# A change to a kernel

A Trainium2 kernel in Tile. Each change is traced through the code before it is run; then its result is given, and at the end why.

## The reference

~~~python
import math
import jax, jax.numpy as jnp
from jax import lax
import numpy as np
D_MODEL = 2048
BATCH = 1
SEQ = 256
DEPTH = 1
N_HEADS = 16
QK_NOPE_DIM = 128
ROPE_DIM = 64
V_HEAD_DIM = 128
Q_LORA_RANK = 512
KV_LORA_RANK = 512
MLA_WIDTH = N_HEADS * V_HEAD_DIM
CONV_WIDTH = D_MODEL
CONV_K = 3
ROPE_THETA = 10000.0
RMS_EPS = 1e-6
BLOCK_Q = 128
IN_SPLIT = [
    Q_LORA_RANK,
    KV_LORA_RANK,
    ROPE_DIM,
    MLA_WIDTH,
    CONV_WIDTH,
    CONV_WIDTH,
    CONV_WIDTH,
    CONV_WIDTH,
    D_MODEL,
    D_MODEL,
]
IN_TOTAL = sum(IN_SPLIT)
kernel_name = "hybrid_mla_shortconv_gated_merge"
def _rmsnorm(x, g):
    xf = x.astype(jnp.float32)
    r = lax.rsqrt(jnp.mean(xf * xf, axis=-1, keepdims=True) + RMS_EPS)
    return (xf * r * g.astype(jnp.float32)).astype(x.dtype)
def _rope_tables(positions):
    inv_freq = ROPE_THETA ** (-jnp.arange(0, ROPE_DIM, 2, dtype=jnp.float32) / ROPE_DIM)
    ang = positions.astype(jnp.float32)[..., None] * inv_freq
    return jnp.cos(ang), jnp.sin(ang)
def _apply_rope(x, cos, sin):
    xf = x.astype(jnp.float32)
    x1, x2 = jnp.split(xf, 2, axis=-1)
    out = jnp.concatenate([x1 * cos - x2 * sin, x1 * sin + x2 * cos], axis=-1)
    return out.astype(x.dtype)
def _causal_mla_attention(q_nope, q_rope, k_nope, k_rope, v):
    b, s, h, _ = q_nope.shape
    nb = s // BLOCK_Q
    scale = 1.0 / math.sqrt(QK_NOPE_DIM + ROPE_DIM)
    qn_blocks = q_nope.reshape(b, nb, BLOCK_Q, h, QK_NOPE_DIM).transpose(1, 0, 2, 3, 4)
    qr_blocks = q_rope.reshape(b, nb, BLOCK_Q, h, ROPE_DIM).transpose(1, 0, 2, 3, 4)
    key_pos = jnp.arange(s, dtype=jnp.int32)
    def one_block(args):
        qn, qr, blk = args
        sc = (jnp.einsum('bqhd,bkhd->bhqk', qn, k_nope)
              + jnp.einsum('bqhr,bkr->bhqk', qr, k_rope)).astype(jnp.float32) * scale
        q_pos = blk * BLOCK_Q + jnp.arange(BLOCK_Q, dtype=jnp.int32)
        mask = key_pos[None, :] <= q_pos[:, None]
        sc = jnp.where(mask[None, None], sc, -jnp.inf)
        p = jax.nn.softmax(sc, axis=-1).astype(v.dtype)
        return jnp.einsum('bhqk,bkhd->bqhd', p, v)
    out = lax.map(one_block, (qn_blocks, qr_blocks, jnp.arange(nb, dtype=jnp.int32)))
    return out.transpose(1, 0, 2, 3, 4).reshape(b, s, h, V_HEAD_DIM)
def setup_inputs(seed: int = 0) -> dict:
    key = jax.random.key(seed)
    ks = jax.random.split(key, 16)
    f32 = jnp.float32
    def w(k, shape, fan_in):
        return jax.random.normal(k, shape, f32) * (fan_in ** -0.5)
    def gain(k, n):
        return 1.0 + 0.02 * jax.random.normal(k, (n,), f32)
    x = jax.random.normal(ks[0], (BATCH, SEQ, D_MODEL), f32)
    start = jax.random.randint(ks[1], (BATCH, 1), 0, 1024, dtype=jnp.int32)
    positions = start + jnp.arange(SEQ, dtype=jnp.int32)[None, :]
    return {
        "x": x,
        "positions": positions,
        "pre_norm_g": gain(ks[2], D_MODEL),
        "w_in": w(ks[3], (D_MODEL, IN_TOTAL), D_MODEL),
        "q_a_norm_g": gain(ks[4], Q_LORA_RANK),
        "w_q_b": w(ks[5], (Q_LORA_RANK, N_HEADS * (QK_NOPE_DIM + ROPE_DIM)), Q_LORA_RANK),
        "kv_a_norm_g": gain(ks[6], KV_LORA_RANK),
        "w_kv_b": w(ks[7], (KV_LORA_RANK, N_HEADS * (QK_NOPE_DIM + V_HEAD_DIM)), KV_LORA_RANK),
        "conv_w": w(ks[8], (CONV_K, CONV_WIDTH), CONV_K),
        "w_o_mla": w(ks[9], (MLA_WIDTH, D_MODEL), MLA_WIDTH),
        "w_o_conv": w(ks[10], (CONV_WIDTH, D_MODEL), CONV_WIDTH),
        "w_out": w(ks[11], (D_MODEL, D_MODEL), D_MODEL),
        "post_norm_g": gain(ks[12], D_MODEL),
    }
def reference(x, positions, pre_norm_g, w_in, q_a_norm_g, w_q_b, kv_a_norm_g, w_kv_b,
              conv_w, w_o_mla, w_o_conv, w_out, post_norm_g):
    b, s, _ = x.shape
    cos, sin = _rope_tables(positions)
    for _layer in range(DEPTH):
        h = _rmsnorm(x, pre_norm_g)
        proj = jnp.einsum('bsd,de->bse', h, w_in)
        cuts = [int(c) for c in np.cumsum(IN_SPLIT)[:-1]]
        (q_a, c_kv, k_rope, z_mla, c_in, b_gate, c_gate, z_conv,
         g_mla, g_conv) = jnp.split(proj, cuts, axis=-1)
        q = jnp.einsum('bsr,re->bse', _rmsnorm(q_a, q_a_norm_g), w_q_b)
        q = q.reshape(b, s, N_HEADS, QK_NOPE_DIM + ROPE_DIM)
        q_nope, q_rope = q[..., :QK_NOPE_DIM], q[..., QK_NOPE_DIM:]
        kv = jnp.einsum('bsr,re->bse', _rmsnorm(c_kv, kv_a_norm_g), w_kv_b)
        kv = kv.reshape(b, s, N_HEADS, QK_NOPE_DIM + V_HEAD_DIM)
        k_nope, v = kv[..., :QK_NOPE_DIM], kv[..., QK_NOPE_DIM:]
        q_rope = _apply_rope(q_rope, cos[:, :, None, :], sin[:, :, None, :])
        k_rope = _apply_rope(k_rope, cos, sin)
        attn = _causal_mla_attention(q_nope, q_rope, k_nope, k_rope, v)
        attn = attn.reshape(b, s, MLA_WIDTH) * jax.nn.silu(z_mla)
        y_mla = jnp.einsum('bse,ed->bsd', attn, w_o_mla)
        u = c_gate * c_in
        u_pad = jnp.pad(u, ((0, 0), (CONV_K - 1, 0), (0, 0)))
        conv = sum(conv_w[k] * u_pad[:, k:k + s] for k in range(CONV_K))
        y_conv = jnp.einsum('bse,ed->bsd', b_gate * conv * jax.nn.silu(z_conv), w_o_conv)
        merged = jax.nn.sigmoid(g_mla) * y_mla + jax.nn.sigmoid(g_conv) * y_conv
        out = jnp.einsum('bsd,de->bse', merged, w_out)
        x = x + _rmsnorm(out, post_norm_g)
    return x
_drawn_inputs = setup_inputs
def setup_inputs(seed=0):
    import zlib
    import numpy as np
    out = dict(_drawn_inputs(seed))
    spreads = {}
    factors = {'q_a_norm_g': 8.0, 'kv_a_norm_g': 8.0, 'post_norm_g': 4.103}
    for name, (base, spread) in spreads.items():
        noise = np.random.default_rng([zlib.crc32(name.encode()), seed]).standard_normal(out[name].shape)
        drawn = base * np.exp(spread * noise) if base else spread * noise
        out[name] = __import__('jax').numpy.asarray(drawn.astype(out[name].dtype))
    for name, factor in factors.items():
        out[name] = (out[name] * factor).astype(out[name].dtype)
    return out
~~~

## The kernel

This version passes the check below. Parts that the changes do not touch are left out, as marked.

~~~python
import math
from contextlib import ExitStack
import numpy as np
import concourse.bass as bass
import concourse.tile as tile
from concourse import mybir
from concourse._compat import with_exitstack
from concourse.masks import make_causal_mask, make_identity
F32 = mybir.dt.float32
F32R = mybir.dt.float32r
I32 = mybir.dt.int32
AF = mybir.ActivationFunctionType
ALU = mybir.AluOpType
PSUM = bass.MemoryType.PSUM
P = 128
S = 256
NT = S // P
D = 2048
KD = D // P
H = 16
DN = 128
DR = 64
DV = 128
R = 512
KR = R // P
HG = 2
NG = H // HG
HV = 4
NV = H // HV
EPS = 1e-6
SCALE = 1.0 / math.sqrt(DN + DR)
MASKED = -3e38
UNIT = 2048
LINE = 32
HALF = UNIT // 2
SQ = S // 4
XW = S + R
PV = {}
# ... lines 39 to 45 left out
PV_N = _at
def _two_pi():
    from fractions import Fraction
    return Fraction("6.28318530717958647692528676655900576839433879875021164195")
def _parts_exact(bits, n):
    from fractions import Fraction
    x = _two_pi()
    out = []
    for _ in range(n):
        e = math.frexp(float(x))[1]
        q = Fraction(2) ** (e - bits)
        c = (x / q).__floor__() * q
        out.append(float(c))
        x -= c
    return out
FINE = _parts_exact(9, 7)
COARSE = _parts_exact(16, 3)
_terms = [(2.0**29 * c, 0, c) for c in FINE] + [(2.0**14 * c, 1, c) for c in FINE]
TERMS = [(w, c) for m, w, c in sorted(_terms, reverse=True) if m > 2.0**-29]
@with_exitstack
def tile_layer(ctx: ExitStack, tc: tile.TileContext, xw, w0, xb, x, pos, pvec, post_g, wc, wz, wcv, wkr, wqk, wqr, wv, cwr, wsq, xf, out):
    nc = tc.nc
    def matmul(*a, **kw):
        return tc.keep_in_program_order(nc.tensor.matmul(*a, **kw))
    const = ctx.enter_context(tc.tile_pool(name="const", bufs=1))
    top = ctx.enter_context(tc.tile_pool(name="top", bufs=1, side="right"))
    ssq = top.tile([P, NT, LINE // 2], F32, name="ssq")
    part = top.tile([P, LINE], F32, name="part")[:, :NT]
    row_s = [top.tile([P, LINE], F32, name=f"fss{t}")[:, :1] for t in range(NT)]
    row_r = [top.tile([P, LINE], F32, name=f"frr{t}")[:, :1] for t in range(NT)]
    ident = top.tile([P, P], F32, name="ident")
    top.tile([P, 184 - P], F32, name="top_pad")
    wpool = ctx.enter_context(tc.tile_pool(name="wpool", bufs=1))
    psum = ctx.enter_context(tc.tile_pool(name="psum", bufs=1, space=PSUM))
    dram = ctx.enter_context(tc.tile_pool(name="dram", bufs=1, space=bass.MemoryType.DRAM))
    plan = []
    def add(ap, width=UNIT):
        plan.append((ap, width))
        return len(plan) - 1
# ... lines 85 to 94 left out
    order = []
# ... lines 96 to 118 left out
    def load_raw(i):
        ap, w = plan[i]
        t = early.get(i)
        if t is None:
            t = wpool.tile([P, UNIT], F32, name=f"raw{i}", tag="raw", bufs=3)
# ... lines 124 to 140 left out
    def split_unit(i):
        t, w = raws.pop(i), plan[i][1]
        parts = []
        if i == u_kr:
            t = t[:, :w].rearrange("p (k c) -> p k c", k=KD)
            for h in range(2):
                both = wpool.tile([P, HALF], F32R, name=f"whi{i}_{h}", tag="whi", bufs=5)
# ... lines 148 to 153 left out
        if i <= u_qa[-1]:
            hi, lo = (wpool.tile([P, HALF], F32R, name=f"{o}{i}", tag=o, bufs=5) for o in ("whi", "wlo"))
# ... lines 156 to 162 left out
        for h in range(0, w, HALF):
            n = min(HALF, w - h)
            if u_out[3, 0] <= i < u_out[3, 3]:
                both = spool.tile([P, 2, HALF], F32R, name=f"whl{i}_{h}", tag=LAST[len(last_parts)], bufs=1)
                last_parts.append(both)
                hi, lo = both[:, 0, :], both[:, 1, :]
            else:
                hi = wpool.tile([P, HALF], F32R, name=f"whi{i}_{h}", tag="whi", bufs=5)
                lo = wpool.tile([P, HALF], F32R, name=f"wlo{i}_{h}", tag="wlo", bufs=5)
# ... lines 172 to 174 left out
    def ahead(i, raw=3, split=1):
        while done["raw"] < min(i + raw, done["end"]):
            load_raw(done["raw"])
            done["raw"] += 1
        while done["split"] < min(i + 1 + split, done["end"]):
            while done["raw"] <= done["split"]:
                load_raw(done["raw"])
                done["raw"] += 1
            split_unit(done["split"])
            done["split"] += 1
    def take(i):
        ahead(i)
        return pieces(splits.pop(i))
    def pieces(parts):
        def piece(j, n):
            o = j * n
            h, o = o // HALF, o % HALF
            return parts[h][0][:, o : o + n], parts[h][1][:, o : o + n]
        return piece
    def bank(name, tag="mm", bufs=4):
        return psum.tile([P, 512], F32, name=name, tag=tag, bufs=bufs)
    def product(ps, a, b, first, last, **kw):
        (ah, al), (bh, bl) = a, b
        matmul(ps, ah, bh, start=first, stop=False, **kw)
        matmul(ps, ah, bl, start=False, stop=False, **kw)
        matmul(ps, al, bh, start=False, stop=last, **kw)
    def products(items, **kw):
        for ps, (ah, al), (bh, _), first, _ in items:
            matmul(ps, ah, bh, start=first, stop=False, **kw)
            matmul(ps, al, bh, start=False, stop=False, **kw)
        for ps, (ah, _), (_, bl), _, last in items:
            matmul(ps, ah, bl, start=False, stop=last, **kw)
    def first_parts(blocks):
        for ps, w, both, first, _ in blocks:
            matmul(ps[:, :], w[0], both, start=first, stop=False)
    def second_parts(blocks):
        for ps, w, both, _, last in blocks:
            matmul(ps[:, :S], w[1], both[:, :S], start=False, stop=last)
    def split_act(hi, lo, src, keep=False, later=False):
        a = nc.scalar.activation(hi, src, AF.Copy)
        b = nc.vector.tensor_tensor(lo, src, hi.bitcast(F32), op=ALU.subtract)
        if keep:
            tc.keep_in_program_order(a)
        if keep or later:
            tc.keep_in_program_order(b)
    pv = const.tile([P, -(-PV_N // LINE) * LINE + S], F32, name="pv")
    nc.scalar.dma_start(out=pv[:, :], in_=pvec)
    x_first = pv[:, -(-PV_N // LINE) * LINE :]
    def col(name, k=0):
        o, _ = PV[name]
        return pv[:, o + k : o + k + 1]
    const.tile([P, P], F32, name="place")
    mhalf = const.tile([P, 1], F32, name="mhalf")
    nc.gpsimd.memset(mhalf[:, :], -0.5)
    hpi = const.tile([P, 1], F32, name="hpi")
    nc.gpsimd.memset(hpi[:, :], math.pi / 2)
    warm = const.tile([P, 1], F32, name="warm")
    nc.scalar.activation(warm[:, :], mhalf[:, :], AF.Sigmoid)
    idle = bank("idle", tag="st", bufs=1)
    one = nc.const_aps.tensor(1.0, [P, P], F32)
    for _ in range(8):
        matmul(idle[:, :P], one, one, start=True, stop=True)
    const.tile([P, LINE - 8 + 112 + P], F32, name="const_pad")
    cos_t = const.tile([P, S], F32, name="cos_t")
    sin_t = const.tile([P, S], F32, name="sin_t")
    r_x = const.tile([P, S], F32, name="r_x")
    r_both = const.tile([P, LINE], F32, name="r_both")
    nc.gpsimd.memset(r_both[:, :], 0.0)
    r_col, r_sq = r_both[:, :NT], r_both[:, NT : 2 * NT]
    main = ctx.enter_context(ExitStack())
    hp = main.enter_context(tc.tile_pool(name="hp", bufs=1, reuse_waits="tile"))
    def both_tile(n, i):
        return hp.tile([P, 4, 2 * S], F32R, name=f"{n}_both{i}", tag=f"both{i}", bufs=1)
    class Both:
        def __init__(self, n):
            self.tiles = [both_tile(n, i) for i in range(4)]
        def __getitem__(self, key):
            p, k, s = key
            return self.tiles[k // 4][p, k % 4, s]
    x_both = Both("x")
    fstack = ctx.enter_context(ExitStack())
    fp = fstack.enter_context(tc.tile_pool(name="fp", bufs=1, side="right"))
    at_f = fp.tile([P, H, S], F32, name="at_f")
    cv_f = fp.tile([P, KD, S], F32, name="cv_f")
    bstack = ctx.enter_context(ExitStack())
    bp = bstack.enter_context(tc.tile_pool(name="bp", bufs=1, side="right"))
    estack = main.enter_context(ExitStack())
    early_pool = estack.enter_context(tc.tile_pool(name="early_pool", bufs=1))
    lstack = ctx.enter_context(ExitStack())
    lp = lstack.enter_context(tc.tile_pool(name="lp", bufs=1, side="right"))
    qa = lp.tile([P, KR, 2 * S], F32R, name="qa")
    ckv = lp.tile([P, KR, 2 * S], F32R, name="ckv")
    kr = bp.tile([P, 2, S], F32R, name="kr")
    mask = bp.tile([P, 3 * P], F32, name="mask")
    nc.gpsimd.memset(mask[:, :], 0.0)
    for o in (0, 2 * P):
        make_causal_mask(nc, mask[:, o : o + P], mask_val=MASKED)
    lat_f = {n: at_f[:, 4 * i : 4 * i + 4, :].rearrange("p (t k) s -> p t (k s)", t=NT) for i, n in enumerate(("qa", "ckv"))}
    kr_f, kr_g = at_f[:, 8, :], at_f[:, 9, :]
# ... lines 274 to 277 left out
    def temp(name, shape=(P, S), dt=F32, bufs=2, tag=None):
        tag, n = tag or name.rstrip("0123456789_"), shape[-1]
        if n % LINE == 0:
            return bp.tile(list(shape), dt, name=name, tag=tag, bufs=bufs)
        return bp.tile([P, -(-n // LINE) * LINE], dt, name=name, tag=tag, bufs=bufs)[:, :n]
    def turned(src, via, n, far=None, queue=nc.gpsimd):
        via = via[:, : P * n]
        v = via.rearrange("p (q k x) -> p q k x", q=4, k=n)
        nc.vector.transpose(v.rearrange("p q k x -> p k q x"), src)
        if far is None:
            far = dram.tile([P, P * n], F32, name="far", tag=f"far{n}", bufs=4)[:, :]
        def go():
            f = far.rearrange("(q y) (i m) -> i y q m", q=4, i=4)
            for i in range(4):
                m = via[32 * i : 32 * i + 32, :].rearrange("y (q m) -> y q m", q=4)
                tc.keep_in_program_order(queue.dma_start(out=f[i], in_=m))
        def come(dst):
            tc.keep_in_program_order(queue.dma_start(out=dst, in_=far))
        return go, come
    def by_rows(t, n):
        return t.rearrange("p (i k x) -> p k i x", i=4, k=n)
    def quarters(t):
        return t.rearrange("p k (i x) -> p k i x", i=4)
    def split_scaled(dst, src, k):
        if k < 3:
            a = nc.vector.tensor_scalar(dst[:, k, :S], src, col("pre_g", k), None, op0=ALU.mult)
        else:
            a = nc.scalar.activation(dst[:, k, :S], src, AF.Copy, scale=col("pre_g", k))
        tc.keep_in_program_order(a)
        tc.keep_in_program_order(
            nc.vector.scalar_tensor_tensor(
                dst[:, k, S:], src, col("pre_g", k), dst[:, k, :S].bitcast(F32), op0=ALU.mult, op1=ALU.subtract
            )
        )
    def squares(name, chunks):
        ss = temp(f"ss_{name}", (P, NT), tag="rms_s")
        for t, (src, junk) in enumerate(chunks):
            a = nc.scalar.activation(junk, src, AF.Square, accum_out=ss[:, t : t + 1])
            if name == "x":
                tc.keep_in_program_order(a)
        return ss
    def inverse_root(r, v):
        tc.keep_in_program_order(
            nc.gpsimd.tensor_tensor(r, v, mhalf[:, :].to_broadcast([P, NT]), op=ALU.pow)
        )
    def input_norm():
# ... lines 324 to 331 left out
        far = dram.tile([NT, S // NT], F32, name="far_r")
# ... lines 333 to 340 left out
    def whole(dst, ps):
        t = temp("half")
        nc.scalar.activation(t[:, :], ps[:, S:], AF.Copy)
        nc.vector.tensor_tensor(dst, ps[:, :S], t[:, :], op=ALU.add)
    def rows(dst):
        tc.keep_in_program_order(nc.vector.tensor_tensor(dst, dst, r_x[:, :], op=ALU.mult))
    for n, shape, bufs in (("qn_hi", (P, HG, S), 1), ("qn_lo", (P, HG, S), 1), ("kn", (P, 2, HG, S), 1), ("qr", (P, HG, S), 2)):
# ... lines 348 to 352 left out
    def tables():
        pi = tables_pi
        y, n1, n2, r = (temp(f"ta_{n}", (P, SQ), bufs=1) for n in "ymnr")
        def scale(*a, **kw):
            tc.keep_in_program_order(nc.gpsimd.tensor_scalar(*a, **kw))
        def minus(*a):
            tc.keep_in_program_order(nc.gpsimd.tensor_tensor(*a, op=ALU.subtract))
        tc.keep_in_program_order(nc.gpsimd.tensor_copy(y[:, :], pi[:, :]))
        scale(r[:, :], y[:, :], col("freq"), None, op0=ALU.mult)
        def less(r, n, c):
            scale(y[:, :], n[:, :], c, None, op0=ALU.mult)
            minus(r[:, :], r[:, :], y[:, :])
# ... lines 365 to 383 left out
        def copied(dst, src):
            tc.keep_in_program_order(nc.gpsimd.tensor_copy(dst, src))
# ... lines 386 to 396 left out
        yield
    def rope(src, dst, keep=False):
        a, b = temp("rp_a", bufs=1), temp("rp_b", bufs=1)
        first = nc.vector.tensor_tensor(a[:, :], src, cos_t[:, :], op=ALU.mult)
        if keep:
            tc.keep_in_program_order(first)
        for q in range(4):
            i, o = slice(32 * q, 32 * q + 32), slice(32 * (q ^ 1), 32 * (q ^ 1) + 32)
            nc.vector.tensor_tensor(b[o, :], src[i, :], sin_t[i, :], op=ALU.mult)
        nc.vector.tensor_tensor(dst, a[:, :], b[:, :], op=ALU.add)
    def latent_products(pss, k, w, wk):
        cols = [x_both[:, k, o : o + P] for o in (0, P, S, S + P)]
        wh, wl_ = w(wk, R)
        for i, ws, first, last in ((0, wh, True, False), (2, wh, False, False), (0, wl_, False, True)):
            for t in range(NT):
                matmul(
                    pss[t][:, :], cols[i + t], ws, start=first and k == 0, stop=last and k == KD - 1
                )
    def latent_norm(name, pss, then=None):
# ... lines 416 to 424 left out
        far = dram.tile([P, NT * R], F32, name=f"far_{name}")
# ... lines 426 to 432 left out
    def latent_split(name, both, g):
        f = lat_f[name].rearrange("p t (i k x) -> p k t i x", i=4, k=KR)
        for k in range(KR):
            hi, lo = (both[:, k, o : o + S].rearrange("p (t i x) -> p t i x", t=NT, i=4) for o in (0, S))
            tc.keep_in_program_order(nc.scalar.activation(hi, f[:, k], AF.Copy, scale=col(g, k)))
            tc.keep_in_program_order(
                nc.vector.scalar_tensor_tensor(lo, f[:, k], col(g, k), hi.bitcast(F32), op0=ALU.mult, op1=ALU.subtract)
            )
# ... lines 441 to 472 left out
    def key_rope():
        rows(kr_f)
        rope(kr_f, kr_f, True)
        split_act(kr[:, 0, :], kr[:, 1, :], kr_f)
    def pair(name, shape, bufs=1):
        return [temp(f"{name}_{n}", shape, F32R, bufs, tag=f"{name}_{n}") for n in ("hi", "lo")]
# ... lines 479 to 486 left out
        def rest():
            second_parts(blocks)
            for ps in pss:
                f = temp("f")
                whole(f[:, :], ps)
                yield f
# ... lines 493 to 509 left out
    def group_r(g):
        kw = {} if g else {"tag": "cv", "bufs": 2}
        rest = narrow([f"qr{g}"], take(u_grp["r", g]), 0, qa, **kw)
        yield
        qr = temp("qr", (P, HG, S), F32R)
        (f,) = rest()
        rope(f[:, :], f[:, :])
        for j in range(HG):
            own, other = (slice(DR * i, DR * i + DR) for i in (j, 1 - j))
            split_act(qr[own, j, :], qr[other, j, :], f[own, :], g == 0)
        groups["r", g] = qr
    def group_v(v):
        vv = pair("vv", (P, NT, HV * DV))
        w = take(u_grp["v", v])
        for t in range(NT):
            ps = bank(f"vv{v}_{t}", **({"tag": "cv", "bufs": 2} if v else {}))
            for k in range(KR):
                c = [ckv[:, k, o + t * P : o + (t + 1) * P] for o in (0, S)]
                product(ps[:, :], c, w(k, HV * DV), k == 0, k == KR - 1)
            split_act(vv[0][:, t, :], vv[1][:, t, :], ps[:, :], v == 0)
        groups["v", v] = vv
        yield
    def make(i, j, *more):
        return {"a": group_a, "r": group_r, "v": group_v}[i](j, *more)
    def finish_all(*steps):
        for g in steps:
            for _ in g:
                pass
# ... lines 538 to 581 left out
        go, come = turned(p[:, :], temp("via", (P, 3 * P), bufs=1), 3)
        go()
        return p, lambda: come(p[:, :])
    def turn(p):
        pt = temp("pt", (P, 2, 3 * P), F32R, 1)
        hi, lo = (pt[:, j : j + 1, :].rearrange("p o (k q) -> p (o k) q", k=3) for j in range(2))
        split_act(quarters(hi), quarters(lo), by_rows(p[:, :], 3), True)
        return pt
# ... lines 590 to 611 left out
    far_at, far_cv, far_m = (
        [dram.tile([P, NT * 512], F32, name=f"far_{n}{g}") for g in range(4)] for n in ("at", "cv", "m")
    )
    z_ps = {}
    def quarter(pss, w, i):
        for t in range(NT):
            for k4 in range(4):
                k = 4 * i + k4
                a = [x_both[:, k, o + t * P : o + (t + 1) * P] for o in (0, S)]
                product(pss[t][:, :], a, w(k4, 512), k == 0, k == KD - 1)
    def gates(v, i):
        if i == 0:
            z_ps["now"] = [bank(f"z{v}_{t}") for t in range(NT)]
        quarter(z_ps["now"], take(u_gate[v][i]), i)
    def gates_done(v):
        for t in range(NT):
            ps, g, r = z_ps["now"][t], at_t[:, v, t, :], r_col[:, t : t + 1]
            nc.scalar.activation(g, ps[:, :], AF.Sigmoid, scale=r)
            now = nc.vector.scalar_tensor_tensor(g, ps[:, :], r, g, op0=ALU.mult, op1=ALU.mult)
            if v == 0:
                tc.keep_in_program_order(now)
    def gates_turn(v, t):
        g = at_t[:, v, t, :]
        go, come = turned(g, temp("cw", (P, 512), bufs=2), 4)
        go()
        return lambda: come(g)
# ... lines 638 to 668 left out
    def channels_join(j, t):
        u, w = cv_t[:, j, t, :], cv_w[:, t, :]
        nc.vector.tensor_tensor(u, u, w, op=ALU.mult)
        via = temp("cw", (P, 512), bufs=2) if t else temp("mv2", (P, 512), bufs=1, tag="mv2x")
        go, _ = turned(u, via, 4, far_cv[j][:, 512 * t : 512 * (t + 1)])
        go()
        return lambda: None
    def taps(j, t):
        u, parts = cv_t[:, j, t, :], []
        def bring(dst, src):
            tc.keep_in_program_order(nc.gpsimd.dma_start(out=dst, in_=src))
        for d in (1, 2):
            m = temp(f"mv{d}", (P, 512), bufs=1, tag=f"mv{d}x")
            if t:
                bring(m[:d, :], cv_t[P - d :, j, 0, :])
            else:
                tc.keep_in_program_order(nc.gpsimd.memset(m[:d, :], 0.0))
            bring(m[d:, :], u[: P - d, :])
            parts.append(m[:, :])
        def tap(d):
            cw = temp("cw", (P, 512), bufs=2)
            bring(cw[:, :], cwr[2 - d : 3 - d, 512 * j : 512 * (j + 1)].to_broadcast([P, 512]))
            return cw
        def join(dst, a, b, op):
            tc.keep_in_program_order(nc.vector.tensor_tensor(dst, a, b, op=op))
# ... lines 694 to 703 left out
    cv_w = bp.tile([P, NT, 512], F32, name="cv_w")
    KH = KD // 2
    FORMS = ("11", "5", "6", "7", "22", "3", "12")
    far_form = {n: dram.tile([P, KH * 2 * P], F32, name=f"far_form{n}") for n in FORMS}
    def make_forms():
        kq = 2
        area = early_pool.tile([P, 2, kq, S], F32, name="x_area")
        sums_4 = [early_pool.tile([P, kq, P], F32, name=f"form_sum{i}") for i in range(4)]
        for c in range(KH // kq):
            for i in range(2):
                tc.keep_in_program_order(
                    nc.sync.dma_start(
                        out=area[:, i], in_=xf[i][:, c * kq * S : (c + 1) * kq * S].rearrange("p (k s) -> p k s", k=kq)
                    )
                )
            yield
            yield
            for i in range(2):
                for k in range(kq):
                    x = area[:, i, k, :]
                    nc.scalar.activation(x, x, AF.Copy, scale=col("pre_g", KH * i + kq * c + k))
            x = area[:, :, :, :].rearrange("p i k s -> p (i k) s")
            nc.vector.tensor_tensor(x, x, r_x[:, :].unsqueeze(1).to_broadcast([P, 2 * kq, S]), op=ALU.mult)
            yield
            a11, a21 = area[:, 0, :, :P], area[:, 0, :, P:]
            a12, a22 = area[:, 1, :, :P], area[:, 1, :, P:]
            u, w, f7, f3 = (f[:, :, :] for f in sums_4)
            def tt(o, a, b, op):
                nc.vector.tensor_tensor(o, a, b, op=op)
            def part(n, src, sign=1.0):
                f = early_pool.tile([P, kq, 2, P], F32R, name=f"form{n}_{c}", tag="form", bufs=2)
                hi, lo = f[:, :, 0, :], f[:, :, 1, :]
                nc.scalar.activation(hi, src, AF.Copy, scale=sign)
                if sign == 1.0:
                    nc.vector.tensor_tensor(lo, src, hi.bitcast(F32), op=ALU.subtract)
                else:
                    nc.vector.scalar_tensor_tensor(lo, src, sign, hi.bitcast(F32), op0=ALU.mult, op1=ALU.subtract)
                w = kq * 2 * P
                return lambda: tc.keep_in_program_order(
                    nc.sync.dma_start(
                        out=far_form[n][:, c * w : (c + 1) * w], in_=f[:, :, :, :].rearrange("p k j c -> p (k j c)").bitcast(F32)
                    )
                )
            todo = (
                ("11", a11, 1.0, None), ("22", a22, 1.0, None), ("12", a12, 1.0, (u, a22, a21, ALU.subtract)),
                ("5", u, 1.0, (w, u, a11, ALU.add)), ("6", w, -1.0, (f7, a11, a21, ALU.subtract)),
                ("7", f7, 1.0, (f3, w, a12, ALU.subtract)), ("3", f3, 1.0, None),
            )
            for n, src, sign, following in todo:
                go = part(n, src, sign)
                if following:
                    tt(*following)
                yield
                go()
        while True:
            yield
    form, sums = {}, {}
    def bring_form(n):
        tc.keep_in_program_order(
            nc.sync.dma_start(
                out=form[n][:, :, :, :].rearrange("p k j c -> p (k j c)").bitcast(F32), in_=far_form[n][:, :]
            )
        )
    form_steps = make_forms()
    tap, coming, ps_by_head = None, [], {}
    def arrive():
        coming.pop(0)()
    def score(h, later=False):
        made_here = scores(h)
        def rest():
            ps_by_head[h], come = made_here(later)
            coming.append(come)
        return rest if later else rest()
    def turned_unit(far, both, first, tag=None, queue=nc.sync):
        box = []
        def load():
            name = f"turned_{both.name}{first}"
            if tag:
                t = spool.tile([P, UNIT], F32, name=name, tag=tag, bufs=1)
            else:
                t = wpool.tile([P, UNIT], F32, name=name, tag="raw", bufs=3)
            for i, f in enumerate(far):
                tc.keep_in_program_order(queue.dma_start(out=t[:, i * 1024 : (i + 1) * 1024], in_=f[:, :]))
            box.append(t)
        def split(i):
            def go(keep=False):
                for t in range(NT):
                    o = i * 1024 + t * 512
                    split_turned(box[0][:, o : o + 512], both[first + i], t, keep)
            return go
        return [[load if i == 0 else None, split(i), None, None] for i in range(len(far))]
    def split_turned(src, both, t, keep=False):
        ts, lo = slice(t * P, (t + 1) * P), slice(t * P + S, (t + 1) * P + S)
        split_act(quarters(both[:, :, ts]), quarters(both[:, :, lo]), by_rows(src, 4), keep)
    class Late(list):
        def __init__(self, name, make):
            list.__init__(self, [None] * 4)
            self.name, self.make = name, make
        def __getitem__(self, i):
            if list.__getitem__(self, i) is None:
                self[i] = self.make(i)
            return list.__getitem__(self, i)
    at_b, cv_b = (Late(n, lambda i, n=n: both_tile(n, i)) for n in ("at", "cv"))
    at_u = [u for a, b in ((0, 2), (2, 3), (3, 4)) for u in turned_unit(far_at[a:b], at_b, a)]
    cv_u = [u for a, b in ((0, 2), (2, 4)) for u in turned_unit(far_cv[a:b], cv_b, a)]
    for h in range(H):
        v, at = divmod(h, HV)
        if h == H - 2:
            estack.close()
            lstack.close()
            fleft = main.enter_context(tc.tile_pool(name="fleft", bufs=1, reuse_waits="tile"))
            form["11"] = fleft.tile([P, KH, 2, P], F32R, name="form_11", tag="f11", bufs=1)
            for u in range(2):
                early[u_first[u]] = sums["rt", u] = fleft.tile([P, UNIT], F32, name=f"first_rt{u}", tag=f"rt{u}", bufs=1)
# ... lines 818 to 920 left out
    wides = right.enter_context(tc.tile_pool(name="wides", bufs=1, side="right", reuse_waits="tile"))
    spool = right.enter_context(tc.tile_pool(name="spool", bufs=1, side="right", reuse_waits="tile"))
    LAST = ("f5", "f6", "rb0", "rc0", "rc1", "rb1")
    last_parts = []
    def form_tile(pool, n):
        return pool.tile([P, KH, 2, P], F32R, name=f"form_{n}", tag=f"f{n}", bufs=1)
    def sum_tile(name, tag, u):
        pool = fleft if tag == "rt" else spool
        return pool.tile([P, UNIT], F32, name=name, tag=f"{tag}{u}", bufs=1)
    def first_sums(tag):
        for u in range(2):
            sums[tag, u] = sum_tile(f"first_{tag}{u}", tag, u)
# ... lines 933 to 935 left out
        form[n] = form_tile(spool, n)
    first_sums("rc")
    for n in ("6", "7", "22"):
        form[n] = form_tile(spool, n)
    def wide(name, tag, bufs=1):
        return wides.tile([P, 512], F32, name=name, tag=tag, bufs=bufs)
    kept = {}
    def keep(key, t):
        kept[key] = dram.tile([P, 512], F32, name="kept_" + "_".join(map(str, key)))
        tc.keep_in_program_order(nc.sync.dma_start(out=kept[key][:, :], in_=t[:, :]))
    def again(key, t):
        tc.keep_in_program_order(nc.gpsimd.dma_start(out=t[:, :], in_=kept[key][:, :]))
    seq, pending, now = [], {}, [0]
    def later(n, fn):
        pending.setdefault(now[0] + n, []).append(fn)
    def unit(load=None, split=None, mm=None, after=None):
        seq.append([load, split, mm, after])
    def plain(i, pss, both, kk, after=None):
        def load():
            if done["raw"] <= i:
                load_raw(i)
                done["raw"] += 1
        def split():
            if done["split"] <= i:
                split_unit(i)
                done["split"] += 1
            return pieces(splits.pop(i))
        def mm(w):
            if kk == 0:
                pss.extend(bank(f"sq{i}_{t}") for t in range(NT))
            products([
                (
                    pss[t][:, :], [both(k)[:, o + t * P : o + (t + 1) * P] for o in (0, S)], w(k - 4 * kk, 512),
                    k == 0, k == KD - 1,
                )
                for t in range(NT) for k in range(4 * kk, 4 * kk + 4)
            ])
        unit(load, split, mm, after)
    def block(c, n, both, afters, last):
        pss = []
        out = []
        for kk in range(4):
            plain(u_d[c][n][kk], pss, both, kk, (lambda: last(pss)) if kk == 3 else afters.get(kk))
            out.append(seq.pop())
        return out
    met = {}
    def meet(c, t, combine):
        met[c, t] = met.get((c, t), 0) + 1
        if met[c, t] == 2:
            combine(c, t)
    def branch_block(c, both, n, combine):
        sums_of[n, c] = []
        def last(pss):
            for t in range(NT):
                sums_of[n, c].append(pss[t])
                meet((n, c), t, combine)
        return block(c, n, lambda k: both[k // 4][:, k % 4, :], {}, last)
    def weigh(nc_, t):
        n, c = nc_
        g = gate_of[n, c, t]
        nc.vector.tensor_tensor(g[:, :], sums_of[n, c][t][:, :], g[:, :], op=ALU.mult)
        later(1, lambda: keep(("m", c, t), g))
    fetched, wanted = {}, []
    def fetch():
        if wanted:
            c, t = wanted.pop(0)
            fetched[c, t] = wide(f"m{c}_{t}", "y", 2)
            again(("m", c, t), fetched[c, t])
    def merge(nc_, t):
        n, c = nc_
        if (c, t) not in fetched:
            fetch()
        g, m = gate_of[n, c, t], fetched.pop((c, t))
        nc.vector.tensor_tensor(g[:, :], sums_of[n, c][t][:, :], g[:, :], op=ALU.mult)
        nc.vector.tensor_tensor(m[:, :], m[:, :], g[:, :], op=ALU.add)
        go, _ = turned(m[:, :], g[:, :], 4, far_m[c][:, 512 * t : 512 * (t + 1)], nc.sync)
        later(1, go)
        later(1, fetch)
    sums_of, gate_of = {}, {}
    def paired(i, n, c, combine):
        banks, raw, res = {}, {}, {}
        def load(b, k, tag):
            def go():
                t = sums.pop((tag, k % 2)) if (tag, k % 2) in sums else sum_tile(f"b{i}_{b}_{k}", tag, k % 2)
                tc.keep_in_program_order(nc.sync.dma_start(out=t[:, :], in_=wsq[n, c + b, k]))
                raw[b, k] = t
            return go
        def add_by_transfer(dst, b, k):
            tc.keep_in_program_order(nc.gpsimd.dma_start(out=dst[:, :], in_=wsq[n, c + b, k], accum_op=ALU.add))
        def split(name, u, src, plus, then):
            def go():
# ... lines 1027 to 1033 left out
                for h in range(2):
                    hi = wpool.tile([P, HALF], F32R, name=f"shi{i}_{name}{u}_{h}", tag="whi", bufs=5)
                    lo = wpool.tile([P, HALF], F32R, name=f"slo{i}_{name}{u}_{h}", tag="wlo", bufs=5)
# ... lines 1037 to 1040 left out
                return pieces(out)
            return go
        def mm(b, f, u, first, last):
            tag, bufs = {"X": ("st", 1), "Z": ("cv", 2), "Y": ("o", 1)}[b]
            def go(w):
                if first and u == 0:
                    banks[b] = bank(f"s{b}{i}", tag=tag, bufs=bufs)
                products(
                    [
                        (
                            banks[b][:, :], (form[f][:, k, 0, :], form[f][:, k, 1, :]), w(k - 4 * u, 512),
                            first and k == 0, k == KH - 1,
                        )
# ... lines 1054 to 1056 left out
                )
            return go
        def gate_tile(name):
            return wide(f"s{name}{i}", "abcd"[("abcd".index(name) - i) % 4])
        def copy(name, b):
            res[name] = gate_tile(name)
            tc.keep_in_program_order(nc.scalar.activation(res[name][:, :], banks[b][:, :], AF.Copy))
        def plus(name, b):
            nc.vector.tensor_tensor(res[name][:, :], res[name][:, :], banks[b][:, :], op=ALU.add)
        def gate(name, b, t, sign, src=None):
            g = res[name]
            nc.scalar.activation(g[:, :], (g if src is None else src)[:, :], AF.Sigmoid, scale=sign)
            gate_of[n + 2, c + b, t] = g
            meet((n + 2, c + b), t, combine)
        def done_c():
            copy("c", "X")
            later(1, lambda: plus("c", "Z"))
            later(2, lambda: gate("c", 1, 1, -1.0))
        def done_x():
            res["d"] = gate_tile("d")
            gate("d", 0, 1, 1.0, banks["X"])
        def done_z():
            plus("b", "Z")
            later(1, lambda: gate("b", 1, 0, -1.0))
        def done_y():
            plus("a", "Y")
            later(1, lambda: gate("a", 0, 0, 1.0))
        by_transfer = i % 2 == 1
        items = [
            ("Q1", (0, 0), None, None, "11", "X", True, False, lambda: copy("a", "X")),
            ("V5", (0, 0), (1, 0), (1, 1), "5", "Z", True, False, None),
            ("V6", (0, 0), (1, 2), (0, 0) if by_transfer else None, "6", "X", False, False, lambda: copy("b", "X")),
            ("V7", (1, 0), None, None, "7", "X", False, False, done_c),
            ("V3", (1, 2), None, None, "3", "Z", False, True, done_z),
            ("V4", (0, 0), None if by_transfer else (0, 2), None, "22", "X", False, True, done_x),
# ... lines 1092 to 1094 left out
        for name, (nb, k), p, then, f, b, first, last, after in items:
# ... lines 1096 to 1105 left out
    ORDER = ("Q1", "V5", "V6", "V7", "V3", "V4", "Q2")
    def interleave(s, after):
        for name in ORDER:
            seq.extend(s[name])
            seq.extend(after.get(name, []))
    make_identity(nc, ident[:, :])
    p = [branch_block(c, at_b, 2, weigh) for c in range(4)]
    v = [branch_block(c, cv_b, 3, merge) for c in range(4)]
    s0, s1, s2, s3 = (paired(i, *a) for i, a in enumerate(((0, 0, weigh), (0, 2, weigh), (1, 0, merge), (1, 2, merge))))
    M_TAGS = ("f7", "f3", "f22", "f12")
    m_b = Late("m", lambda i: spool.tile([P, 4, 2 * S], F32R, name=f"m_both{i}", tag=M_TAGS[i], bufs=1))
    m_load = [turned_unit(far_m[a:b], m_b, a, tag, nc.gpsimd) for a, b, tag in ((0, 2, "rc0"), (2, 3, "rc1"), (3, 4, "rb1"))]
    interleave(s0, {
        "Q1": p[0][:2], "V5": at_u[2:3] + p[0][2:3] + at_u[3:] + p[0][3:],
        "V6": p[1][:1], "V7": p[1][1:2], "V3": p[1][2:3], "V4": p[1][3:],
    })
    interleave(s1, {"Q1": p[2][:2], "V5": p[2][2:], "V7": p[3][:1], "V3": p[3][1:2], "V4": p[3][2:3], "Q2": p[3][3:]})
    interleave(s2, {
        "Q1": cv_u[:1] + v[0][:1] + cv_u[1:2] + v[0][1:2], "V5": cv_u[2:3] + v[0][2:3] + cv_u[3:] + v[0][3:], "V7": v[1][:1], "V3": v[1][1:2], "V4": v[1][2:3], "Q2": v[1][3:],
    })
    interleave(s3, {"Q1": v[2][:2], "V5": v[2][2:], "V7": v[3][:1], "V3": v[3][1:2]})
    seq.extend(v[3][2:])
    def also(u, fn):
        old = u[3]
        u[3] = lambda: (old and old(), fn())
    for u, m in ((s3["V7"][1], 0), (v[3][3], 1)):
        also(u, m_load[m][0][0])
    also(s3["V4"][0], m_load[0][0][1])
    also(s3["V4"][1], m_load[0][1][1])
    def first_fetches(order):
        wanted.extend(order)
        fetch()
        fetch()
    also(s2["V6"][1], lambda: first_fetches([(0, 1), (0, 0), (1, 0), (1, 1)]))
    also(s3["V6"][1], lambda: first_fetches([(2, 1), (2, 0)]))
    def last_fetches():
        area = spool.tile([P, UNIT], F32, name="m3_area", tag="f6", bufs=1)
        for t in range(NT):
            fetched[3, t] = area[:, 512 * t : 512 * (t + 1)]
            again(("m", 3, t), fetched[3, t])
    also(s3["V7"][1], last_fetches)
    done["end"] = len(plan)
    pos = {id(u): i for i, u in enumerate(seq)}
    at_split = lambda u: max(0, pos[id(u)] - 2)
    raw_units = [u for u in seq if u[0]]
    loads = []
    for i, u in enumerate(raw_units):
        loads.append((at_split(u), at_split(raw_units[i - 3]) + 1 if i > 2 else -1, u[0]))
    for i in range(len(raw_units), len(raw_units) + 3):
        loads.append((len(seq) + i, at_split(raw_units[i - 3]) + 1, lambda: (load_raw(done["raw"]), done.update(raw=done["raw"] + 1))))
    sets = (s0, s1, s2, s3)
    AHEAD = 8
    for i, q in enumerate(sets):
        for name, b, k, tag, freed in (
            ("Q1", 0, 0, "rt", "V4"), ("V5", 1, 0, "rb", "Q2"), ("V6", 1, 2, "rc", "V3"),
            ("Q2" if i % 2 else "V4", 0, 2, "rb", "V7"),
        ):
            for u in range(2):
                if i == 0 and name == "Q1":
                    continue
                need = at_split(q[name][u])
                by = q if freed == "V7" else sets[i - 1] if i else None
                free = max(at_split(by[freed][u]) + 1, need - AHEAD) if by else -1
                loads.append((min(need, at_split(q["V5"][1]) + 1) if free < 0 else need, free, q["load"](b, k + u, tag)))
    for name, n in (("V5", "5"), ("V6", "6"), ("V7", "7"), ("V3", "3"), ("V4", "22"), ("Q2", "12")):
        need = pos[id(s0[name][0])]
        loads.append((need - 1, need - AHEAD, lambda n=n: bring_form(n)))
    loads.sort(key=lambda l: (max(l[1], -1), l[0]))
    ns = 0
    ready = {}
    for j in range(-1, len(seq)):
        while loads and loads[0][1] <= j:
            loads.pop(0)[2]()
        if j < 0:
            continue
        while ns < min(j + 3, len(seq)):
            ready[ns] = seq[ns][1]()
            ns += 1
        now[0] = j
        while j + 3 - (done["split"] - u_out[0, 0]) > len(seq) and done["split"] < u_out[0, 0] + 2:
            split_unit(done["split"])
            done["split"] += 1
# ... lines 1188 to 1195 left out
        for fn in pending.pop(n):
            fn()
    for l in loads:
        l[2]()
    assert not pending
    assert not wanted and not fetched
    last_m = m_load[2][0]
    def out_products(pss, w, kk, ts=range(NT)):
        products([
            (
                pss[t][:, :], [m_b[kk][:, k4, o + t * P : o + (t + 1) * P] for o in (0, S)], w(k4, 512),
                kk == 0 and k4 == 0, kk == 3 and k4 == 3,
            )
            for t in ts for k4 in range(4)
        ])
    pss = [[bank(f"out{c}_{t}") for t in range(NT)] for c in range(2)]
    for i, (c, kk) in enumerate(out_order[:4]):
# ... lines 1213 to 1215 left out
        elif i == 2:
            m_load[1][0][1]()
        out_products(pss[c], w, kk)
    main.close()
    op = ctx.enter_context(tc.tile_pool(name="op", bufs=1))
    xr = op.tile([P, NT, D], F32, name="xr")
    og = op.tile([P, NT, D], F32, name="og")
    gb = op.tile([P, D], F32, name="gb")
    nc.scalar.dma_start(out=gb[:, :], in_=post_g.to_broadcast([P, D]))
    def out_block(c, t, ps):
        cs = slice(512 * c, 512 * c + 512)
        junk = op.tile([P, 512], F32, name=f"junk{c}_{t}", tag="junk", bufs=2)
        nc.scalar.activation(junk[:, :], ps[:, :], AF.Square, accum_out=ssq[:, t, c : c + 1])
        if c == 3 and t:
            return ps
        og_now = nc.vector.tensor_tensor(og[:, t, cs], ps[:, :], gb[:, cs], op=ALU.mult)
        if c == 3:
            tc.keep_in_program_order(og_now)
    last = []
    def row_norm(t):
        ss, rr = row_s[t], row_r[t]
        nc.scalar.activation(ss[:, :], ssq[:, t, 3:4], AF.Sqrt, scale=1.0 / D, bias=part[:, t : t + 1])
        tc.keep_in_program_order(nc.vector.reciprocal(rr[:, :], ss[:, :]))
        return rr
    def normed(t, a, b, rr):
        cs = slice(a, b)
        r = nc.vector.scalar_tensor_tensor(
            og[:, t, cs], og[:, t, cs], rr[:, 0:1], xr[:, t, cs], op0=ALU.mult, op1=ALU.add
        )
        tc.keep_in_program_order(r)
    def store(t, a, b, src):
        tc.keep_in_program_order(nc.sync.dma_start(out=out[t * P : (t + 1) * P, a:b], in_=src))
    def finish(t):
        rr = row_norm(t)
        for a, b in ((0, 256), (256, 512), (512, 1024), (1024, 1536), (1536, 2048)):
            normed(t, a, b, rr)
            store(t, a, b, og[:, t, a:b])
    def finish_by_two(t, ps):
# ... lines 1254 to 1258 left out
        dg = op.tile([P, P], F32, name="dg")
        tc.keep_in_program_order(nc.scalar.activation(dg[:, :], ident[:, :], AF.Copy, scale=rr[:, 0:1]))
        o = op.tile([P, 512], F32, name="o_fin")
# ... lines 1262 to 1295 left out
def _cols(w):
    k, n = w.shape
    return np.ascontiguousarray(
        w.reshape(k // P, P, n // P, P).transpose(2, 1, 0, 3)
    ).reshape(n // P, P, k)
def _feat(v):
    return v.reshape(-1, P).T
def kernel(x, positions, pre_norm_g, w_in, q_a_norm_g, w_q_b, kv_a_norm_g, w_kv_b,
# ... lines 1304 to 1317 left out
    def grouped(w):
        w = _cols(np.ascontiguousarray(w).reshape(R, -1)).reshape(NG, -1, P, R)
        return np.ascontiguousarray(w.transpose(0, 2, 1, 3)).reshape(NG, P, -1)
# ... lines 1321 to 1325 left out
    cols = {
        "pre_g": _feat(arr(pre_norm_g)), "q_g": _feat(arr(q_a_norm_g)), "kv_g": _feat(arr(kv_a_norm_g)),
        "freq": np.tile(freq, 4)[:, None],
# ... lines 1329 to 1360 left out
    for name, a in arrays.items():
        ins[f"{name}_dram"] = a
        args.append(
            nc.dram_tensor(f"{name}_dram", a.shape, mybir.dt.from_np(a.dtype), kind="ExternalInput").ap()
        )
    args.append(nc.dram_tensor("out_dram", (S, D), F32, kind="ExternalOutput").ap())
# ... lines 1367 to 1371 left out
~~~

## The check

Each version is built for the chip and then run in the instruction-level simulator with its race detector on. The run must end, and the outputs must be finite and agree with the reference within bounds. A version can fail by a data race, a semaphore race, a deadlock, NaN or inf, wrong values, a read of memory that it has not written, or a refusal by the build. The simulator fills memory that was never written with NaN and refuses most reads of bytes that still belong to an earlier tile. Tile gives a tile its slot at its first write; tiles of one tag take their slots in the order in which the code first writes them, while other ready work may be reordered; a deadlock over slots is found when the kernel is built.

## Change 1, to the kernel above

~~~diff
--- before.py
+++ after.py
@@ -235,8 +235,6 @@
     for _ in range(8):
         matmul(idle[:, :P], one, one, start=True, stop=True)
     const.tile([P, LINE - 8 + 112 + P], F32, name="const_pad")
-    cos_t = const.tile([P, S], F32, name="cos_t")
-    sin_t = const.tile([P, S], F32, name="sin_t")
     r_x = const.tile([P, S], F32, name="r_x")
     r_both = const.tile([P, LINE], F32, name="r_both")
     nc.gpsimd.memset(r_both[:, :], 0.0)
@@ -264,6 +262,8 @@
     lp = lstack.enter_context(tc.tile_pool(name="lp", bufs=1, side="right"))
     qa = lp.tile([P, KR, 2 * S], F32R, name="qa")
     ckv = lp.tile([P, KR, 2 * S], F32R, name="ckv")
+    cos_t = bp.tile([P, S], F32, name="cos_t")
+    sin_t = bp.tile([P, S], F32, name="sin_t")
     kr = bp.tile([P, 2, S], F32R, name="kr")
     mask = bp.tile([P, 3 * P], F32, name="mask")
     nc.gpsimd.memset(mask[:, :], 0.0)
@@ -708,7 +708,7 @@
     def make_forms():
         kq = 2
         area = early_pool.tile([P, 2, kq, S], F32, name="x_area")
-        sums_4 = [early_pool.tile([P, kq, P], F32, name=f"form_sum{i}") for i in range(4)]
+        sums_2 = [early_pool.tile([P, kq, P], F32, name=f"form_sum{i}") for i in range(2)]
         for c in range(KH // kq):
             for i in range(2):
                 tc.keep_in_program_order(
@@ -727,11 +727,11 @@
             yield
             a11, a21 = area[:, 0, :, :P], area[:, 0, :, P:]
             a12, a22 = area[:, 1, :, :P], area[:, 1, :, P:]
-            u, w, f7, f3 = (f[:, :, :] for f in sums_4)
+            u, w = (f[:, :, :] for f in sums_2)
             def tt(o, a, b, op):
                 nc.vector.tensor_tensor(o, a, b, op=op)
             def part(n, src, sign=1.0):
-                f = early_pool.tile([P, kq, 2, P], F32R, name=f"form{n}_{c}", tag="form", bufs=2)
+                f = early_pool.tile([P, kq, 2, P], F32R, name=f"form{n}_{c}", tag="form", bufs=3)
                 hi, lo = f[:, :, 0, :], f[:, :, 1, :]
                 nc.scalar.activation(hi, src, AF.Copy, scale=sign)
                 if sign == 1.0:
@@ -746,8 +746,8 @@
                 )
             todo = (
                 ("11", a11, 1.0, None), ("22", a22, 1.0, None), ("12", a12, 1.0, (u, a22, a21, ALU.subtract)),
-                ("5", u, 1.0, (w, u, a11, ALU.add)), ("6", w, -1.0, (f7, a11, a21, ALU.subtract)),
-                ("7", f7, 1.0, (f3, w, a12, ALU.subtract)), ("3", f3, 1.0, None),
+                ("5", u, 1.0, (w, u, a11, ALU.add)), ("6", w, -1.0, (u, a11, a21, ALU.subtract)),
+                ("7", u, 1.0, (w, w, a12, ALU.subtract)), ("3", w, 1.0, None),
             )
             for n, src, sign, following in todo:
                 go = part(n, src, sign)
@@ -994,12 +994,12 @@
         n, c = nc_
         g = gate_of[n, c, t]
         nc.vector.tensor_tensor(g[:, :], sums_of[n, c][t][:, :], g[:, :], op=ALU.mult)
-        later(1, lambda: keep(("m", c, t), g))
+        later(4, lambda: keep(("m", c, t), g))
     fetched, wanted = {}, []
     def fetch():
         if wanted:
             c, t = wanted.pop(0)
-            fetched[c, t] = wide(f"m{c}_{t}", "y", 2)
+            fetched[c, t] = wide(f"m{c}_{t}", "y", 3)
             again(("m", c, t), fetched[c, t])
     def merge(nc_, t):
         n, c = nc_
@@ -1008,8 +1008,8 @@
         g, m = gate_of[n, c, t], fetched.pop((c, t))
         nc.vector.tensor_tensor(g[:, :], sums_of[n, c][t][:, :], g[:, :], op=ALU.mult)
         nc.vector.tensor_tensor(m[:, :], m[:, :], g[:, :], op=ALU.add)
-        go, _ = turned(m[:, :], g[:, :], 4, far_m[c][:, 512 * t : 512 * (t + 1)], nc.sync)
-        later(1, go)
+        go, _ = turned(m[:, :], g[:, :], 4, far_m[c][:, 512 * t : 512 * (t + 1)], nc.gpsimd if c == 3 else nc.sync)
+        later(0 if c == 3 else 4 if c < 2 else 3, go)
         later(1, fetch)
     sums_of, gate_of = {}, {}
     def paired(i, n, c, combine):
@@ -1134,8 +1134,8 @@
     also(s3["V4"][1], m_load[0][1][1])
     def first_fetches(order):
         wanted.extend(order)
-        fetch()
-        fetch()
+        for _ in range(min(3, len(order))):
+            fetch()
     also(s2["V6"][1], lambda: first_fetches([(0, 1), (0, 0), (1, 0), (1, 1)]))
     also(s3["V6"][1], lambda: first_fetches([(2, 1), (2, 0)]))
     def last_fetches():
~~~

### Trace

1. The hunks, in order.
   - `cos_t`, `sin_t` leave `const` (1 KiB per partition each).
   - They reappear in `bp`, on the right side, ahead of `kr`.
   - `make_forms`: four `form_sum` tiles become two.
   - `u, w` replace `u, w, f7, f3`; tag `form` goes from 2 to 3 slots.
   - `todo` reuses `u` for form 7 and `w` in place for form 3.
   - `weigh`: the `keep` DMA moves from `later(1)` to `later(4)`; tag `y` in `wides` goes from 2 to 3 slots.
   - `merge`: the store `go` into `far_m[c]` uses the Pool queue for c = 3, with delay 0 (c = 3), 4 (c < 2) or 3 (c = 2), where all were 1.
   - `first_fetches` issues up to three fetches.

2. Names and lifetime of the tables. `bp` is opened before the new lines, and `rope` reads the tables through its closure. Its printed uses are `key_rope` and `group_r`, both belonging to the phase that allocates from `bp`. The body that fills them is partly left out, but the names and shapes are unchanged. No earlier printed read exists.

3. Space. `const` loses 2 KiB and `bp` gains 2 KiB, so the first phase balances. In `early_pool` two sums of 2·128·4 = 1 KiB go, and one more `form` slot of 2·2·128·4 = 2 KiB comes, again a balance. In the last phase `wides` gains 512·4 = 2 KiB, which equals what `const` gave up. Growth is nil on each account.

4. Is a sum overwritten before its reader? For each c: "12" writes u = a22 − a21. "5" reads u, then w = u + a11. "6" reads w through `part`, then u = a11 − a21, after form 5's two reads of u were traced. "7" reads the new u, then w = w − a12, after form 6's reads. "3" reads w. The old code computed f3 from the same w and a12. The tracked write-after-read edges order each reuse across the two engines, and the in-place VectorE form has identical input and output patterns. The values match.

5. Numbering the end of `seq`, with L its length. `interleave(s3, ...)` has no entry for V4 or Q2, and `seq.extend(v[3][2:])` follows. Backwards: v[3][3] = L−1, v[3][2] = L−2, Q2 = L−4, L−3, V4 = L−6, L−5, v[3][1] = L−7, V3 = L−9, L−8, v[3][0] = L−10, V7 = L−12, L−11, V6 = L−14, L−13, v[2][2:] = L−16, L−15, V5 = L−18, L−17, v[2][:2] = L−20, L−19, Q1 = L−22, L−21. Before it, s2 ends with V4[1] = L−27, v[1][2] = L−26, Q2 = L−25, L−24, v[1][3] = L−23.

6. Does a delayed `keep` collide with the next set's gate tile? The tags rotate, so set i's d and set i+1's a share a tag with one slot. In s0, V4[1] at x weighs (0,1); x+1 is p[1][3], x+2 and x+3 are Q2, x+4 is s1's Q1[0], x+5 is Q1[1], whose `copy("a", "X")` writes the successor. `keep` is emitted at x+4, before it. In s1 the slack is wider, since p[3][3] follows Q2. The order of emission holds.

7. Do the c < 2 stores reach DRAM in time? (0,1) merges at L−27, and its go lands at L−23, before the s3 copy at L−21 that takes its tag. (0,0) is gated at Q2[1]+1 = L−23; (1,0) and (1,1) meet at v[1][3] = L−23. Their gos fall at L−19. `m_load[0][0][0]`, the load of `far_m[0]` and `far_m[1]`, runs after V7[1] at L−11. These writes are traced ahead of the read.

8. The three fetches: (0,1), (0,0), (1,0) take the three `y` slots; (1,1) is fetched one unit after the (0,1) merge at L−27, whose last use of its m is the `turned` transpose. `wanted` then empties, and the two of s3 come at L−13 after the s2 merges. Slots suffice.

9. The c = 2 stores. The sums of c = 2 arrive at v[2][3] = L−15, so the gate is the second `meet`. (2,1): `done_x` at V4[1] = L−5 merges at once; its go falls at L−2. (2,0): `done_y` runs `plus("a", "Y")` and `later(1, lambda: gate("a", 0, 0, 1.0))`. The Q2 item itself is left out, but bank Y and form 12 have only that item left to them, so this is Q2[1] = L−3, with the gate and the merge at L−2. The go is then `later(3, go)` = L+1, where it was L−1.

10. Who reads `far_m[2]`, and when? `for u, m in ((s3["V7"][1], 0), (v[3][3], 1))` attaches `m_load[1][0][0]` to the callback of v[3][3], at L−1. That load runs `queue.dma_start(out=t[:, i * 1024 : ...], in_=f[:, :])` over all 1024 columns of `far_m[2]`. No j reaches L+1, because the loop ends at L−1. The go can therefore run only in the final emptying, under `for fn in pending.pop(n)`, ahead of `assert not pending`. The lines around the pop are partly left out, but with either order inside an iteration the load at L−1 precedes a call due at L+1. The old due point L−1 was ahead of the load.

11. Can dependency tracking restore the order? It derives edges from trace order: the load has no earlier writer for columns 0 to 511 of `far_m[2]`, and the later go becomes a write after a read. Each quarter c has its own DRAM tile, so nothing older lies there. The load also sits on the Pool queue while the go sits on SP, and the Trainium skill's page on DMA orders dependent transfers only by a completion wait, which here points the wrong way. Columns 0 to 511, the t = 0 half, are read unwritten on every schedule.

12. c = 3: its merges come in v[3][3]'s callback, and delay 0 is either popped there or emptied at the end; the load of `far_m[3]` is `last_m`, used after the asserts. No second fault appears there.

13. Forecast: the sums, gate tags and slots close. The store of (2,0) is traced after the load that consumes it, so the load of `far_m[2]` should meet never-written DRAM first. NaN spreading to the output is the same fault seen later.

Verdict before the run: it reads memory that it has not written, or goes out of bounds (chance of passing: 8 in 100).

### Result

The version produced NaN or inf.

~~~text
NonfiniteError: far_m2_650 has 65536 nan elements, 50%
~~~

## Trying a fix

Steps 9 to 11 found this. The message names far_m2, and its 65536 elements, 50%, are 128 × 512: the t = 0 half that step 10's load reads before step 9's go. The slip is the 3 in the `later` line of `merge`, too long for (2,0).

~~~diff
--- before.py
+++ after.py
@@ -1010,5 +1010,5 @@
         nc.vector.tensor_tensor(m[:, :], m[:, :], g[:, :], op=ALU.add)
         go, _ = turned(m[:, :], g[:, :], 4, far_m[c][:, 512 * t : 512 * (t + 1)], nc.gpsimd if c == 3 else nc.sync)
-        later(0 if c == 3 else 4 if c < 2 else 3, go)
+        later(0 if c == 3 else 4 if c < 2 else 3 if t else 1, go)
         later(1, fetch)
     sums_of, gate_of = {}, {}
~~~

The go of (2,0) returns to L−1, the point at which the passing kernel wrote it ahead of the load. The go of (2,1) keeps its delay of 3 and falls at L−2, also ahead. The gate tiles of the last set have no successor, and no slot or byte is added. What remains is a fault that the NaN hid, in the c = 3 stores on the Pool queue or the reused sums; the counts for both close. Chance of passing: 91 in 100.

The patched version passed the check.

The pass bears out that a `go` of (2,0) due at L−1 is traced ahead of the load; the forecast's order there rested on left-out lines and the starting kernel's pass. That the NaN half is t = 0 is reckoned, not printed. The patch cures the fault and gives up the longer delay of (2,0) alone; tracing the load later was another place. The sums, slots and queues are not tested alone, and the patched version was not run on a chip.

## Why change 1 failed

The rule comes from the code and Tile: dependencies follow trace order, so a store traced after the load is a write after a read, and no wait makes the load see it. In the starting kernel `later(1, go)` protected the half by making its store due at L−1. That a call due there is traced before the callback of `v[3][3]` rests on left-out lines, and both passing runs fit it.

A chip would be harmed too: the load would take old HBM bytes into the final product (not run).

The trace in hindsight. The forecast named the right fault and place, though the verdict's class was a read of unwritten memory and the run reported NaN in `far_m2` itself. Steps 9 and 10 decided it, and step 11 drew the consequence that the tracked edge points the wrong way. Step 9 rests on the left-out Q2 item, and step 10 on the left-out lines around `pending.pop(n)`, including "The old due point L−1 was ahead of the load"; the results fit both, and the patched version passes with the store due at L−1 again. No second fault was named, and none showed.

To carry over. When a deferred store or the load that consumes it moves in a traced schedule, compute the store's due index against the index where the load is traced, and where the two are equal find which is traced first: Tile takes dependencies from trace order, so a store traced later cannot feed an earlier load of the same bytes.
